# A change to a kernel

A Trainium2 kernel in raw Bass. Each change is traced through the code before it is run; then its result is given, and at the end why.

## The inputs

From the reference program:

~~~python
D_MODEL = 1024
BATCH = 1
SEQ = 128
DEPTH = 1
DEC_BATCH = 1
DEC_SEQ = 128
PAST_LEN = 128
GRID_W = 64
HEAD_DIM = 64
ATT_HEADS = 8
ATT_KV_HEADS = 2
ATT_WIDTH = ATT_HEADS * HEAD_DIM
KV_WIDTH = ATT_KV_HEADS * HEAD_DIM
RW_HEADS = 4
RW_WIDTH = RW_HEADS * HEAD_DIM
RW_DECAY_LORA = 64
RW_AAA_LORA = 64
RW_GATE_LORA = 128
RW_GN_EPS = 64e-5
HG_HEADS = 4
HG_WIDTH = HG_HEADS * HEAD_DIM
HG_CHUNK = 32
HG_F_MIN = 1e-6
MIX_WIDTH = ATT_WIDTH + RW_WIDTH + HG_WIDTH
IN_SIZES = (ATT_WIDTH, KV_WIDTH, KV_WIDTH, RW_WIDTH, RW_WIDTH, RW_WIDTH, 2 * RW_DECAY_LORA, 2 * RW_AAA_LORA, RW_GATE_LORA, HG_WIDTH, 2 * HG_WIDTH, HG_WIDTH, HG_WIDTH)
IN_WIDTH = ATT_WIDTH + 2 * KV_WIDTH + 3 * RW_WIDTH + 2 * RW_DECAY_LORA + 2 * RW_AAA_LORA + RW_GATE_LORA + 5 * HG_WIDTH
N_EXPERTS = 32
TOP_K = 4
EXPERT_FF = D_MODEL
SWIGLU_LIMIT = 7.0
SWIGLU_ALPHA = 1.702
MOE_BLOCK = 128
Q_BLOCK = 128
ROPE_THETA = 10000.0
NORM_EPS = 1e-6
~~~

The reference program's inputs, by name, type and shape:

~~~text
x_prompt: float32 [1, 128, 1024]
x_sample: float32 [1, 128, 1024]
cache_att_k: float32 [1, 1, 2, 128, 64]
cache_att_v: float32 [1, 1, 2, 128, 64]
state_rwkv: float32 [1, 1, 2, 4, 64, 64]
state_hgrn: float32 [1, 1, 2, 4, 64, 64]
c: float32 [1, 1024]
c_ctx: float32 [1024]
w_mod: float32 [1, 1024, 6144]
b_mod: float32 [1, 6144]
norm_mix_g: float32 [1, 1024]
norm_ffn_g: float32 [1, 1024]
w_in: float32 [1, 1024, 3200]
w_out: float32 [1, 1024, 1024]
att_qnorm_g: float32 [1, 64]
att_knorm_g: float32 [1, 64]
rw_w0: float32 [1, 2, 256]
rw_w2: float32 [1, 2, 64, 256]
rw_a0: float32 [1, 2, 256]
rw_a2: float32 [1, 2, 64, 256]
rw_g2: float32 [1, 128, 256]
rw_kk: float32 [1, 256]
rw_ka: float32 [1, 256]
rw_rk: float32 [1, 4, 64]
rw_gn_g: float32 [1, 256]
rw_gn_b: float32 [1, 256]
hg_lb: float32 [1, 2, 256]
hg_norm_g: float32 [1, 64]
router_w: float32 [1, 1024, 32]
router_b: float32 [1, 32]
moe_w_gu: float32 [1, 32, 1024, 2048]
moe_b_gu: float32 [1, 32, 2048]
moe_w_down: float32 [1, 32, 1024, 1024]
moe_b_down: float32 [1, 32, 1024]
final_norm_g: float32 [1024]
~~~

## The kernel

This version passes the check below. Parts that the changes do not touch are left out, as marked.

~~~python
from contextlib import ExitStack
import math
import numpy as np
import concourse.bass as bass
from concourse import mybir
F32 = mybir.dt.float32
I32 = mybir.dt.int32
U32 = mybir.dt.uint32
ALU = mybir.AluOpType
ACT = mybir.ActivationFunctionType
AX = mybir.AxisListType
P = 128
D = 1024
KC = D // P
DH = 64
FF = 1024
NE = 32
TOPK = 4
CAP = 64
NBATCH = 2 * P // CAP
EPS = 1e-6
GN_EPS = 64e-5
DECAY = math.exp(-0.5)
ALPHA, LIMIT = 1.702, 7.0
AQ, AK, AV, RR, RK, RV, RWD, RAD, RGD, HQ, HF, HI, HG, IN_W = (
    0, 512, 640, 768, 1024, 1280, 1536, 1664, 1792, 1920, 2176, 2688, 2944, 3200)
PIECES = [(768, 512), (1280, 512), (1792, 512), (2304, 512), (2816, 384), (0, 512), (512, 256)]
SLOT = 4096
NSLOT = 6
FRONT_SLOTS = 3
FRONT_RING = [(0, 1, 2, NSLOT - 1)[i % 4] for i in range(4 + len(PIECES) + 4 + 4)] + [0, 1]
FRONT_ROUNDS = [FRONT_RING.count(j) for j in range(NSLOT)]
LEVELS = [64, 32, 16, 8]
DIAG = 8
def layout(items):
    at, out = 0, {}
    for name, n in items:
        out[name] = (at, at + n)
        at += n
    return out, at
CONST, CONST_W = layout([
    ("ident", P), ("cent0", P), ("excl0", P), ("cent1", P), ("excl1", P), ("halves0", 2), ("halves1", 2),
    ("hg0", 6 * P), ("hg1", 6 * P), ("after0", P), ("after1", P),
    ("merge0", 7 * P), ("merge1", 7 * P), ("diag0", P), ("diag1", P),
    ("tri0", 2 * P), ("tri1", 2 * P), ("sel", 8 * P), ("ones", P), ("iota", (NBATCH + 1) * P), ("iota_e", NE),
    ("cos", 32), ("sin", 32)])
PARAM, PARAM_W = layout([
    ("fin_g", D), ("w0", 512), ("a0", 512), ("kk", 256), ("ka", 256), ("rk", 256), ("gn_g", 256), ("gn_b", 256),
    ("lb", 512), ("q_g", DH), ("k_g", DH), ("hg_g", DH), ("router_b", NE), ("ffn_g", D)])
def constants():
    c = np.zeros((P, CONST_W), np.float32)
    def put(name, a):
        lo, hi = CONST[name]
        c[:, lo:hi] = a.reshape(a.shape[0], -1)
    r, t = np.arange(P)[:, None], np.arange(P)[None, :]
    put("ident", (r == t) * 1.0)
    for d in range(2):
        before = (r < t) if d == 0 else (r > t)
        upto = before | (r == t)
        first = ((r < 64) if d == 0 else (r >= 64)) * np.ones((1, P), bool)
        put(f"cent{d}", upto * 1.0 - first)
        put(f"excl{d}", before * 1.0 - first)
# ... lines 63 to 84 left out
    put("sel", sel)
    put("ones", np.ones((P, P)))
    io = np.stack([np.concatenate([np.arange(CAP), np.arange(CAP)]) + b * CAP for b in range(NBATCH + 1)])
    put("iota", np.broadcast_to(io[None], (P, NBATCH + 1, P)))
    put("iota_e", np.broadcast_to(np.arange(NE)[None], (P, NE)))
# ... lines 90 to 95 left out
def psum_jobs():
# ... lines 97 to 125 left out
    jobs += [("router",), ("pos",)]
    return {name: k for k, name in enumerate(jobs)}
def build(nc, a):
    jobs = psum_jobs()
    with ExitStack() as ctx:
        def sb(name, shape, dt=F32):
            return ctx.enter_context(nc.sbuf_tensor(name, shape, dt))
        sems = {}
        def sem(name):
            if name not in sems:
                sems[name] = ctx.enter_context(nc.semaphore(name))
            return sems[name]
        ring = sb("ring", [P, NSLOT, SLOT])
        const = sb("const_sb", [P, CONST_W])
        param = sb("param_sb", [P, PARAM_W])
        proj = sb("proj", [P, 2, IN_W])
        hT_t = sb("hT", [P, 2 * D])
# ... lines 143 to 146 left out
        small = sb("small", [P, 256])
        router_w = sb("router_w_sb", [P, KC, NE])
        bank = [ctx.enter_context(nc.psum_tensor(f"bank{i}", [P, 512], F32)) for i in range(8)]
        hT = hT_t[:, :].rearrange("p (s c t) -> p s c t", s=2, c=KC)
        h = h_t[:, :].rearrange("p (s n) -> p s n", s=2)
        scratch = ring[:, FRONT_SLOTS:, :].rearrange("p a b -> p (a b)")
        def C(name):
            lo, hi = CONST[name]
            return const[:, lo:hi]
        def Pm(name):
            lo, hi = PARAM[name]
            return param[:, lo:hi]
        ident, ones = C("ident"), C("ones")
        def carve(base, items):
            offs, w = layout(items)
            assert w <= base.shape[1], (w, base.shape)
            return {n: base[:, lo:hi] for n, (lo, hi) in offs.items()}
        keep = carve(scratch, [("w2", 256), ("a2", 256), ("g2", 256), ("ck", P), ("cv", P), ("rw_st", 512), ("hg_st", 512), ("c_silu", 256),
                               ("s0", 512)])
        temp = scratch[:, 2816:]
        early = carve(temp[:, 0:2 * SLOT - 2816], [("c", 256), ("csig", 256), ("g_col", KC), ("sq", D),
                             ("modT", 512), ("s1", 2 * KC)])
        rw = carve(temp, [("th", 256), ("loraT", 384), ("kk", 256), ("W", 1024), ("sa", 1024), ("g", 256),
                          ("X", 1024), ("TL", 2048), ("AK", 2048), ("Y", 1024)])
        front = ring[:, 0:FRONT_SLOTS, :].rearrange("p a b -> p (a b)")
        hg = carve(front, [("q", 256), ("gg", 256), ("fs", 512), ("kf", 512), ("logf", 512), ("qT", 256), ("kT", 512),
                          ("qL", 3072), ("kL", 2560), ("E", 1792), ("att", 1024), ("kh", 512), ("st", 256)])
        hg_att, hg_E = hg, hg["E"]
        at = carve(temp, [("sq", 640), ("qn", 640), ("rope", 640), ("t1", 320), ("t2", 320), ("t3", 320), ("t4", 320),
                          ("qT", 512), ("kT", 256), ("S", 2048), ("PT", 2048)])
        flat = proj[:, :, :].rearrange("p s n -> p (s n)")
        gate1, scale2, shift2 = proj[:, :, RR:RR + D], proj[:, :, RR + D:RR + 2 * D], h
        moe = carve(flat, [("xe", 512), ("xeT", 512), ("glu", 512), ("sig", 512), ("lin", 512), ("act", 512),
                           ("actT", 512), ("y", 512), ("hot", 2 * CAP), ("hotg", 2 * P), ("scat", 2 * P), ("zero", 512)])
        gate2 = mix
        bias_row = param[0:1, D:D + 3 * D]
        sel_e = carve(small[:, :], [("pos", 2 * NE), ("gate", 2 * NE), ("m8", 16), ("e4", 8), ("a", 16), ("b", 16), ("c", 16),
                                    ("idxf", 8), ("d", 16), ("cnt", 1), ("cnt_i", 1), ("idx8", 16)])
        idx8 = sel_e["idx8"].bitcast(U32).rearrange("p (s k) -> p s k", s=2)
        count_i = sel_e["cnt_i"].bitcast(I32)
        one8 = hT_t[:, 0:2 * TOPK * NE].rearrange("p (s k e) -> p s k e", s=2, k=TOPK)
        logits = hT_t[:, 512:512 + 2 * NE].rearrange("p (s e) -> p s e", s=2)
        selm = hT_t[:, 640:640 + 2 * NE].rearrange("p (s e) -> p s e", s=2)
        tmp_e = hT_t[:, 768:768 + 2 * TOPK * NE].rearrange("p (s k e) -> p s k e", s=2, k=TOPK)
        pos = sel_e["pos"].rearrange("p (s e) -> p s e", s=2)
        gate = sel_e["gate"].rearrange("p (s e) -> p s e", s=2)
        full = [sem(f"bank_full{i}") for i in range(8)]
        free = [sem(f"bank_free{i}") for i in range(8)]
        ring_full = [sem(f"ring_full{i}") for i in range(NSLOT)]
        ring_used = [sem(f"ring_used{i}") for i in range(NSLOT)]
        phase = sem("phase")
        def open_bank(pe, *name):
            k = jobs[name]
            if k >= 8:
                pe.wait_ge(free[k % 8], k // 8)
            return bank[k % 8]
        def filled(ins, *name):
            ins.then_inc(full[jobs[name] % 8], 1)
        def take(eng, *name):
            k = jobs[name]
            eng.wait_ge(full[k % 8], k // 8 + 1)
            return bank[k % 8]
        def done(ins, *name):
            ins.then_inc(free[jobs[name] % 8], 1)
        class Steps:
            def __init__(self, eng, name):
                self.eng, self.sem, self.n = eng, sem(name), 0
            def __call__(self, ins):
                ins.then_inc(self.sem, 1)
                self.n += 1
                self.eng.wait_ge(self.sem, self.n)
        def end_phase(eng, k):
            eng.drain().then_inc(phase, 1)
            eng.wait_ge(phase, 3 * (k + 1))
        def bc(ap, shape, *axes):
            for ax in axes:
                ap = ap.unsqueeze(ax)
            return ap.to_broadcast(shape)
        PH_EARLY, PH_MIX, PH_AT, PH_MID, PH_ROUTE = 0, 1, 3, 5, 6
# ... lines 226 to 230 left out
        def _(sp):
            def ring_load(i, src, width):
                s = FRONT_RING[i]
                if FRONT_RING[:i].count(s):
                    sp.wait_ge(ring_used[s], FRONT_RING[:i].count(s))
                n = src.shape[1] * width
                sp.dma_start(ring[:, s, 0:n].rearrange("p (c n) -> p c n", n=width), src).then_inc(ring_full[s], 16)
            i = 0
            def mod_loads(g, js, i):
                for j in js:
                    ring_load(i, w_mod[:, 2 * j:2 * j + 2, 2048 * g:2048 * (g + 1)], 2048)
                    i += 1
                return i
            i = mod_loads(0, range(4), i)
            for n, (lo, w) in enumerate(PIECES):
                ring_load(i, w_in[:, :, lo:lo + w], w)
                i += 1
                if n < 4:
                    i = mod_loads(1 + n // 2, range(2 * (n % 2), 2 * (n % 2) + 2), i)
            sp.wait_ge(phase, 3 * PH_AT)
            sp.wait_ge(sem("hg_out"), 16)
            for j in range(2):
                ring_load(i, w_out[:, 4 * j:4 * j + 4, :], D)
                i += 1
            def expert_load(e, j):
                wgu = a["moe_w_gu"][0, bass.ds(e, 1)].rearrange("e (c p) n -> p (e c) n", p=P) if not isinstance(e, int) \
                    else a["moe_w_gu"][0, e].rearrange("(c p) n -> p c n", p=P)
                wdn = a["moe_w_down"][0, bass.ds(e, 1)].rearrange("e (c p) n -> p (e c) n", p=P) if not isinstance(e, int) \
                    else a["moe_w_down"][0, e].rearrange("(c p) n -> p c n", p=P)
                src = wgu[:, 2 * j:2 * j + 2, :] if j < 4 else wdn[:, 4 * (j - 4):4 * (j - 4) + 4, :]
                w = 2048 if j < 4 else D
                sp.dma_start(ring[:, j, :].rearrange("p (c n) -> p c n", n=w), src).then_inc(ring_full[j], 16)
            for j in range(NSLOT):
                if FRONT_ROUNDS[j]:
                    sp.wait_ge(ring_used[j], FRONT_ROUNDS[j])
                if j == FRONT_SLOTS:
                    sp.wait_ge(phase, 3 * PH_MID)
                    sp.wait_ge(sem("cache_out"), 16 * 2)
                expert_load(0, j)
            with sp.Fori(1, NE) as e:
                for j in range(NSLOT):
                    sp.wait_ge(ring_used[j], e + FRONT_ROUNDS[j])
                    expert_load(e, j)
            sp.wait_ge(sem("counted"), 1)
            need = sp.value_load(count_i[0:1, 0:1])
            with sp.If(need > CAP):
                with sp.Fori(1, NBATCH) as b:
                    with sp.Fori(0, NE) as e:
                        for j in range(NSLOT):
                            sp.wait_ge(ring_used[j], b * NE + e + FRONT_ROUNDS[j])
                            expert_load(e, j)
            sp.wait_ge(sem("y_ready"), 2)
            for s, name in enumerate(("y_prompt", "y_sample")):
                sp.dma_start(a[name][0], h[:, s, :]).then_inc(sem("y_out"), 16)
            sp.wait_ge(sem("y_out"), 32)
        @block.gpsimd
        def _(pool):
# ... lines 288 to 322 left out
                           hg_att["st"].rearrange("p (a v) -> p a v", a=4)).then_inc(sem("hg_out"), 16)
            pool.wait_ge(sem("rw_state"), 1)
            pool.dma_start(a["new_state_rwkv"][0, 0].rearrange("d h v k -> v (d h) k"),
                           rw["W"][0:DH, 0:512].rearrange("v (a k) -> v a k", a=8)).then_inc(sem("state_out"), 16)
            pool.wait_ge(sem("state_out"), 16)
            pool.wait_ge(sem("at_keys"), 1)
            pool.dma_start(a["new_att_k"][0, 0].rearrange("g t d -> t g d"),
                           at["qn"][:, 512:640].rearrange("t (g d) -> t g d", g=2)).then_inc(sem("cache_out"), 16)
            pool.dma_start(a["new_att_v"][0, 0].rearrange("g t d -> t g d"),
                           proj[:, 0, AV:AV + P].rearrange("t (g d) -> t g d", g=2)).then_inc(sem("cache_out"), 16)
            def biases(e):
                bg = a["moe_b_gu"][0, bass.ds(e, 1)] if not isinstance(e, int) else a["moe_b_gu"][0, e:e + 1]
                bd = a["moe_b_down"][0, bass.ds(e, 1)] if not isinstance(e, int) else a["moe_b_down"][0, e:e + 1]
                pool.dma_start(bias_row[:, 0:2 * FF], bg).then_inc(sem("bias_gu"), 16)
                pool.dma_start(bias_row[:, 2 * FF:3 * FF], bd).then_inc(sem("bias_down"), 16)
            pool.wait_ge(phase, 3 * (PH_ROUTE + 1))
            biases(0)
            with pool.Fori(1, NE) as e:
                pool.wait_ge(sem("bias_used"), e)
                biases(e)
            pool.wait_ge(sem("counted"), 1)
            need = pool.value_load(count_i[0:1, 0:1])
            with pool.If(need > CAP):
                with pool.Fori(1, NBATCH) as b:
                    with pool.Fori(0, NE) as e:
                        pool.wait_ge(sem("bias_used"), b * NE + e)
                        biases(e)
        @block.tensor
        def _(pe):
            ring_at = [0]
            def next_piece():
                i = ring_at[0]
                ring_at[0] += 1
                slot = FRONT_RING[i]
                pe.wait_ge(ring_full[slot], 16 * (FRONT_RING[:i].count(slot) + 1))
                return slot
            def release(*name, slots):
                pe.wait_ge(full[jobs[name] % 8], jobs[name] // 8 + 1)
                for slot in slots:
                    pe.nop().then_inc(ring_used[slot], 1)
            def modulation(g, js):
                b = open_bank(pe, "mod", g) if js[0] == 0 else bank[jobs[("mod", g)] % 8]
                for j in js:
                    s = next_piece()
                    for kc in range(2):
                        k = 2 * j + kc
                        for q in range(4):
                            mm = pe.matmul(b[32 * q:32 * q + 32, :], keep["c_silu"].rearrange("p (c m) -> p c m", m=32)[:, k],
                                           ring[:, s, kc * 2048 + q * 512:kc * 2048 + (q + 1) * 512],
                                           start=(k == 0), stop=(k == KC - 1), skip_group_check=True)
                    if j < 3:
                        mm.then_inc(ring_used[s], 1)
                if js[-1] == 3:
                    filled(mm, "mod", g)
                    release("mod", g, slots=[s])
            def transposes(name, sources):
                b = open_bank(pe, *name)
                at_col = 0
                for src in sources:
                    rows, cols = src.shape[0], 1
                    for n in src.shape[1:]:
                        cols *= n
                    last = pe.transpose(b[0:cols, at_col:at_col + rows], src, ident[0:rows, 0:rows])
                    at_col += rows
                filled(last, *name)
# ... lines 388 to 397 left out
            pe.wait_ge(sem("hT_sample"), 8)
            for n, (lo, w) in enumerate(PIECES):
                slot = next_piece()
                wv = ring[:, slot, 0:KC * w].rearrange("p (c n) -> p c n", n=w)
                for s in range(2):
                    b = open_bank(pe, "proj", n, s)
                    for c in range(KC):
                        mm = pe.matmul(b[:, 0:w], hT[:, s, c, :], wv[:, c, :], start=(c == 0), stop=(c == KC - 1))
                    filled(mm, "proj", n, s)
                release("proj", n, 1, slots=[slot])
# ... lines 408 to 412 left out
            TL = rw["TL"].rearrange("p (d x n) -> p d x n", d=2, x=4)
            T = hT_t[:, :].rearrange("p (d x a y t) -> p d x a y t", d=2, x=2, a=2, y=2)
            AR = (hT_t[:, :].rearrange("p (d x a y t) -> p x d a y t", d=2, x=2, a=2, y=2)[:, 0],
                  rw["sa"].rearrange("p (d a y t) -> p d a y t", d=2, a=2, y=2))
            LR = h_t[:, :].rearrange("p (d h y t) -> p d h y t", d=2, h=4, y=2)
            AKr = rw["AK"].rearrange("p (d h y t) -> p d h y t", d=2, h=4, y=2)
            X = rw["X"].rearrange("p (d h t) -> p d h t", d=2, h=4)
            Y = rw["Y"].rearrange("p (d h t) -> p d h t", d=2, h=4)
            W = rw["W"].rearrange("p (d h t) -> p d h t", d=2, h=4)
            Ru = rw["X"].rearrange("p (x d n) -> p x d n", x=2, d=2)
            s0 = keep["s0"].rearrange("p (a v) -> p a v", a=4)
            def rwkv_decay_inputs(s):
# ... lines 425 to 430 left out
                for d in range(2):
                    b = open_bank(pe, "rw_wa", s, d)
                    rows = slice(DH * d, DH * d + DH)
                    for x_, (bias, wt) in enumerate((("w0", "w2"), ("a0", "a2"))):
                        o = b[:, 256 * x_:256 * x_ + 256]
                        pe.matmul(o, ones[0:1, :], Pm(bias)[0:1, 256 * d:256 * d + 256], start=True, stop=False)
                        mm = pe.matmul(o, loraT[rows, x_, :], keep[wt][rows, :], start=False, stop=True)
                    filled(mm, "rw_wa", s, d)
                b = open_bank(pe, "rw_g", s)
                filled(pe.matmul(b[:, 0:256], loraT[:, 2, :], keep["g2"], start=True, stop=True), "rw_g", s)
            def rwkv_rows(s):
# ... lines 442 to 456 left out
                for d in range(2):
                    for x_, pair in enumerate(((1, 0), (3, 2))):
                        transposes(("rw_T", s, d, x_), [TL[:, d, y, P * p:P * p + P] for p in range(2) for y in pair])
            def rwkv_pairs(s):
# ... lines 461 to 559 left out
            def hgrn_pairs(s):
                for d in range(2):
                    pe.wait_ge(sem("hg_qL"), 4 * s + 2 * d + 2)
                    for q in range(2):
                        rows = slice(DH * q, DH * q + DH)
                        for lp in range(3):
                            b = open_bank(pe, "hg_att", s, d, q, lp)
                            for l in range(2 * lp, min(2 * lp + 2, 5)):
                                for p in range(2):
                                    o = b[:, 256 * (l % 2) + P * p:256 * (l % 2) + P * p + P]
                                    mm = pe.matmul(o, kL[rows, d, p, l, :], qL[rows, d, p, l, :], start=True, stop=True)
                            filled(mm, "hg_att", s, d, q, lp)
            def hgrn_out(s):
# ... lines 573 to 575 left out
                for n in range(4):
                    if s and n % 2 == 0:
                        for d in range(2):
                            pe.matmul(b[:, DH * n:DH * n + P], qL[:, d, n // 2, 5, :], hst[:, 2 * d + n // 2, :],
                                      start=(d == 0), stop=False, skip_group_check=True)
                    for d in range(2):
                        mm = pe.matmul(b[:, DH * n:DH * n + DH], att[:, d, n, :], v[:, DH * n:DH * n + DH],
                                       start=(s == 0 and d == 0), stop=(d == 1), skip_group_check=True)
                filled(mm, "hg_o", s)
                if s == 0:
# ... lines 586 to 608 left out
            def spread(v):
                g, q0 = ((1, 0), (1, 2), (2, 0), (2, 2))[v]
                for s in range(2):
                    for half in range(2):
                        b = open_bank(pe, "bc", v, s, half)
                        k = P * (2 * (q0 + half) + s)
                        filled(pe.matmul(b[:, :], C("sel")[:, k:k + P], mod_sb[:, g, :], start=True, stop=True),
                               "bc", v, s, half)
            aqT = at["qT"].rearrange("p (i t) -> p i t", i=4)
            for s in range(2):
# ... lines 619 to 623 left out
                for i in range(2 * nk):
                    g, hs = i // nk, [4 // nk * (i % nk) + j for j in range(4 // nk)]
                    b = open_bank(pe, "at_S", s, i)
                    for j, hh in enumerate(hs):
                        mm = pe.matmul(b[:, P * nk * j:P * nk * (j + 1)], aqT[DH * g:DH * g + DH, hh, :],
                                       at["kT"][DH * g:DH * g + DH, 0:P * nk], start=True, stop=True)
# ... lines 630 to 635 left out
                PT = at["PT"].rearrange("k (h b t) -> k h b t", h=8, b=2) if s else \
# ... lines 637 to 639 left out
                for hh in range(8):
                    g = hh // 4
                    vals = ([keep["cv"]] if s else []) + [proj[:, s, AV:AV + P]]
                    for j, val in enumerate(vals):
                        mm = pe.matmul(b[:, DH * hh:DH * hh + DH], PT[:, hh, j, :], val[:, DH * g:DH * g + DH],
                                       start=(j == 0), stop=(j == nk - 1))
                filled(mm, "at_o", s)
                end_phase(pe, PH_AT + s)
            for s in range(2):
                for half in range(2):
# ... lines 650 to 652 left out
            for s in range(2):
                for half in range(2):
                    b = open_bank(pe, "out", s, half)
                    for c in range(KC):
                        wv = ring[:, slots[c // 4], :].rearrange("p (c n) -> p c n", n=D)
                        mm = pe.matmul(b[:, :], hT[:, s, c, :], wv[:, c % 4, 512 * half:512 * half + 512],
                                       start=(c == 0), stop=(c == KC - 1))
                    filled(mm, "out", s, half)
            release("out", 1, 1, slots=slots)
# ... lines 662 to 669 left out
            for s in range(2):
                for c in range(KC):
                    mm = pe.matmul(b[:, NE * s:NE * s + NE], hT[:, s, c, :], router_w[:, c, :],
                                   start=(c == 0), stop=(c == KC - 1))
            filled(mm, "router")
            pe.wait_ge(sem("chosen"), 1)
            b = open_bank(pe, "pos")
            before = C("tri0")[:, 0:P]
            pe.matmul(b[:, 0:NE], before, selm[:, 0, :], start=True, stop=True)
            pe.matmul(b[:, NE:2 * NE], ones, selm[:, 0, :], start=True, stop=False)
            pe.matmul(b[:, NE:2 * NE], before, selm[:, 1, :], start=False, stop=True)
            pe.matmul(b[:, 2 * NE:3 * NE], ones, selm[:, 0, :], start=True, stop=False)
            filled(pe.matmul(b[:, 2 * NE:3 * NE], ones, selm[:, 1, :], start=False, stop=True), "pos")
            end_phase(pe, PH_ROUTE)
            acc = bank[0:4]
            b_glu, b_lin, b_down, b_misc = bank[4:8]
            pe.wait_ge(sem("moe_init"), 1)
            for b in acc:
                pe.matmul(b[:, :], moe["zero"][:, 0:P], moe["zero"], start=True, stop=False, skip_group_check=True)
            def gather():
                for s in range(2):
                    for half in range(2):
                        mm = pe.matmul(b_misc[CAP * half:CAP * half + CAP, :], moe["hot"][:, CAP * s:CAP * s + CAP],
                                       h[:, s, 512 * half:512 * half + 512], start=(s == 0), stop=(s == 1),
                                       skip_group_check=True)
                mm.then_inc(sem("xe_full"), 1)
            def turn(out, src):
                for c in range(4):
                    mm = pe.transpose(out[:, P * c:P * c + P], src[:, P * c:P * c + P], ident)
                return mm
            def scatter():
                for half in range(2):
                    for s in range(2):
                        rows = slice(CAP * half, CAP * half + CAP)
                        mm = pe.matmul(acc[2 * s + half][:, :], moe["scat"][rows, P * s:P * s + P], moe["y"][rows, :],
                                       start=False, stop=False, skip_group_check=True)
                mm.then_inc(sem("scattered"), 1)
            def expert(n):
                xT = moe["xeT"].rearrange("p (c h m) -> p c h m", c=4, h=2)
                aT = moe["actT"].rearrange("p (c h m) -> p c h m", c=4, h=2)
                pe.wait_ge(sem("xeT_sb"), n + 1)
                for j in range(4):
                    pe.wait_ge(ring_full[j], 16 * (n + 1) + 16 * FRONT_ROUNDS[j])
                    for kc in range(2):
                        k = 2 * j + kc
                        for b, o in ((b_glu, 0), (b_lin, FF)):
                            for half in range(2):
                                mm = pe.matmul(b[CAP * half:CAP * half + CAP, :], xT[:, k % 4, k // 4, :],
                                               ring[:, j, 2048 * kc + o + 512 * half:2048 * kc + o + 512 * half + 512],
                                               start=(k == 0), stop=False, skip_group_check=True)
                    mm.then_inc(ring_used[j], 1)
                    if j == 0:
                        pe.wait_ge(sem("y_sb"), n + 1)
                        pe.wait_ge(sem("scat_sb"), n + 1)
                        scatter()
                pe.wait_ge(sem("bias_gu"), 16 * (n + 1))
                for b, o in ((b_glu, 0), (b_lin, FF)):
                    for half in range(2):
                        mm = pe.matmul(b[CAP * half:CAP * half + CAP, :], ones[0:1, 0:CAP],
                                       bias_row[:, o + 512 * half:o + 512 * half + 512],
                                       start=False, stop=True, skip_group_check=True)
                mm.then_inc(sem("gu_full"), 1)
                pe.wait_ge(sem("hot_ready"), n + 2)
                gather()
                pe.wait_ge(sem("act_ready"), n + 1)
                pe.wait_ge(sem("y_sb"), n + 1)
                turn(b_down, moe["act"]).then_inc(sem("actT_full"), 1)
                pe.wait_ge(sem("xe_sb"), n + 2)
                turn(b_misc, moe["xe"]).then_inc(sem("xeT_full"), 1)
                pe.wait_ge(sem("actT_sb"), n + 1)
                for j in range(2):
                    pe.wait_ge(ring_full[4 + j], 16 * (n + 1) + 16 * FRONT_ROUNDS[4 + j])
                    for kc in range(4):
                        k = 4 * j + kc
                        for half in range(2):
                            mm = pe.matmul(b_down[CAP * half:CAP * half + CAP, :], aT[:, k % 4, k // 4, :],
                                           ring[:, 4 + j, D * kc + 512 * half:D * kc + 512 * half + 512],
                                           start=(k == 0), stop=False, skip_group_check=True)
                    mm.then_inc(ring_used[4 + j], 1)
                    if j == 0:
                        pe.wait_ge(sem("xeT_sb"), n + 2)
                        pe.wait_ge(sem("hotg_ready"), n + 1)
                        for s in range(2):
                            mm = pe.transpose(b_misc[:, P * s:P * s + P], moe["hotg"][:, P * s:P * s + P], ident)
                        mm.then_inc(sem("scat_full"), 1)
                pe.wait_ge(sem("bias_down"), 16 * (n + 1))
                for half in range(2):
                    mm = pe.matmul(b_down[CAP * half:CAP * half + CAP, :], ones[0:1, 0:CAP],
                                   bias_row[:, 2 * FF + 512 * half:2 * FF + 512 * half + 512],
                                   start=False, stop=True, skip_group_check=True)
                mm.then_inc(sem("down_full"), 1)
                pe.wait_ge(sem("down_full"), n + 1)
                pe.nop().then_inc(sem("bias_used"), 1)
            pe.wait_ge(sem("hot_ready"), 1)
            gather()
            pe.wait_ge(sem("xe_sb"), 1)
            turn(b_misc, moe["xe"]).then_inc(sem("xeT_full"), 1)
            with pe.Fori(0, NE) as e:
                expert(e)
            need = pe.value_load(count_i[0:1, 0:1])
            with pe.If(need > CAP):
                with pe.Fori(1, NBATCH) as bt:
                    with pe.Fori(0, NE) as e:
                        expert(bt * NE + e)
            pe.wait_ge(sem("last_y"), 2)
            for half in range(2):
                for s in range(2):
                    rows = slice(CAP * half, CAP * half + CAP)
                    mm = pe.matmul(acc[2 * s + half][:, :], moe["scat"][rows, P * s:P * s + P], moe["y"][rows, :],
                                   start=False, stop=True, skip_group_check=True)
            mm.then_inc(sem("acc_full"), 1)
        @block.scalar
        def _(act):
            A = act.activation
            powers = [0]
            def inverse_root(t):
                powers[0] += 1
                act.wait_ge(sem("pow_in"), powers[0])
                A(t, t, ACT.Ln).then_inc(sem("pow_ln"), 1)
                act.wait_ge(sem("pow_ln"), powers[0])
                A(t, t, ACT.Exp, scale=-0.5).then_inc(sem("pow_out"), 1)
# ... lines 791 to 808 left out
            for half in range(2):
# ... lines 810 to 815 left out
                done(act.nop(), "xT", 0, half)
            for n, (lo, w) in enumerate(PIECES):
                b = take(act, "proj", n, 0)
                done(A(proj[:, 0, lo:lo + w], b[:, 0:w], ACT.Copy), "proj", n, 0)
            end_phase(act, PH_EARLY)
            T = hT_t[:, :].rearrange("p (d x n) -> p d x n", d=2, x=2)
            TL = rw["TL"].rearrange("p (d x n) -> p d x n", d=2, x=4)
# ... lines 823 to 860 left out
            def rwkv_solve(s):
                for x_, (job, name) in enumerate((("rw_R", "rw_R_sb"), ("rw_u", "rw_u_sb"))):
                    for d in range(2):
                        b = take(act, job, s, d)
# ... lines 865 to 882 left out
            def hgrn_rows(s):
# ... lines 884 to 898 left out
                E = hg_E.rearrange("p (b n) -> p b n", b=2)
# ... lines 900 to 910 left out
            def hgrn_out(s):
                if s == 0:
                    b = take(act, "hg_after", s)
                    A(hg_att["kh"], b[:, :], ACT.Exp).then_inc(sem("hg_after_sb"), 1)
                    act.wait_ge(sem("hg_after_sb"), 1)
                    done(act.nop(), "hg_after", s)
                    b = take(act, "hg_st", s)
                    A(hg_att["st"], b[:, 0:256], ACT.Copy).then_inc(sem("hg_state"), 1)
                    act.wait_ge(sem("hg_state"), 1)
                    done(act.nop(), "hg_st", s)
                inverse_root(head_rs)
# ... lines 922 to 928 left out
            def spread(v):
                for t in range(2):
                    for half in range(2):
                        b = take(act, "bc", v, t, half)
                        done(A((gate1, shift2, scale2, gate2)[v][:, t, 512 * half:512 * half + 512], b[:, :], ACT.Copy),
                             "bc", v, t, half)
# ... lines 935 to 986 left out
            def gathered(n):
                act.wait_ge(sem("xe_full"), n)
                A(moe["xe"], bank[7][:, :], ACT.Copy).then_inc(sem("xe_sb"), 1)
            def turned(n):
                act.wait_ge(sem("xeT_full"), n)
                A(moe["xeT"], bank[7][:, :], ACT.Copy).then_inc(sem("xeT_sb"), 1)
            def expert(n):
                act.wait_ge(sem("glu_sb"), n + 1)
                A(moe["sig"], moe["glu"], ACT.Sigmoid, scale=ALPHA).then_inc(sem("sig_sb"), 1)
                gathered(n + 2)
                turned(n + 2)
                act.wait_ge(sem("scat_full"), n + 1)
                act.wait_ge(sem("scattered"), n + 1)
                A(moe["scat"], bank[7][:, 0:2 * P], ACT.Copy).then_inc(sem("scat_sb"), 1)
            gathered(1)
            turned(1)
# ... lines 1003 to 1017 left out
        def _(dve):
# ... lines 1019 to 1031 left out
            def rstd(out, ss, scale, eps):
                ts(out, ss, scale, eps, ALU.mult, ALU.add).then_inc(sem("pow_in"), 1)
                powers[0] += 1
                dve.wait_ge(sem("pow_out"), powers[0])
# ... lines 1036 to 1068 left out
            TL = rw["TL"].rearrange("p (d x n) -> p d x n", d=2, x=4)
            T = hT_t[:, :].rearrange("p (d x n) -> p d x n", d=2, x=2)
            LR = h_t[:, :].rearrange("p (d h y) -> p d h y", d=2, h=4)
            AKr = rw["AK"].rearrange("p (d h y) -> p d h y", d=2, h=4)
            X = rw["X"].rearrange("p (d h t) -> p d h t", d=2, h=4)
            Y = rw["Y"].rearrange("p (d h t) -> p d h t", d=2, h=4)
            W = rw["W"].rearrange("p (d h t) -> p d h t", d=2, h=4)
# ... lines 1076 to 1083 left out
            def by_head(ap, n=4):
                return ap.rearrange("p (h d) -> p h d", h=n)
            dve.wait_ge(sem("param_in"), 16 * 14)
            def rwkv_keys(s):
                k = proj[:, s, RK:RK + 256]
                dve.memset(h_t[:, :], 0.0)
                dve.memset(T[DH:P, :, 0, :], 0.0)
                step(dve.memset(rw["AK"], 0.0))
                step(tt(rw["kk"], k, Pm("kk"), ALU.mult))
                step(tt(t1, rw["kk"], rw["kk"], ALU.mult))
                step(dve.tensor_reduce(small8[:, 0:4], by_head(t1), AX.X, ALU.add))
                rstd(small8[:, 4:8], small8[:, 0:4], 1.0, 1e-12)
                step(tt(by_head(rw["kk"]), by_head(rw["kk"]), bc(small8[:, 4:8], [P, 4, DH], 2), ALU.mult))
# ... lines 1097 to 1132 left out
            def rwkv_pairs(s):
                for d in range(2):
# ... lines 1135 to 1147 left out
                    tt(X[:, d], X[:, d], bc(ident, [P, 4, P], 1), ALU.add)
                    tt(Y[:, d], Y[:, d], bc(ident, [P, 4, P], 1), ALU.add).then_inc(sem("rw_XY"), 1)
            def rwkv_solve(s):
                v = proj[:, s, RV:RV + 256]
# ... lines 1152 to 1193 left out
            E = hg_E.rearrange("p (b l t) -> p b l t", b=2, l=7)
# ... lines 1195 to 1263 left out
            for s in range(2):
# ... lines 1265 to 1311 left out
                done(dve.nop(), "at_o", s)
                end_phase(dve, PH_AT + s)
            for s in range(2):
                for half in range(2):
# ... lines 1316 to 1363 left out
            for s in range(2):
                step(tt(tmp_e[:, s], one8[:, s], bc(e4[:, s], [P, TOPK, NE], 2), ALU.mult))
            for s in range(2):
                step(dve.tensor_reduce(gate[:, s, :], tmp_e[:, s].rearrange("p k e -> p e k"), AX.X, ALU.add))
            b = take(dve, "pos")
            step(stt(out=pos, in0=selm, scalar=-1e4, in1=b[:, 0:2 * NE].rearrange("p (s e) -> p s e", s=2),
                     op0=ALU.mult, op1=ALU.add))
            step(ts(pos, pos, 1e4, None, ALU.add))
            step(dve.tensor_reduce(sel_e["cnt"], b[:, 2 * NE:3 * NE], AX.X, ALU.max))
            step(dve.tensor_copy(count_i[:, :], sel_e["cnt"]))
            dve.nop().then_inc(sem("counted"), 1)
            end_phase(dve, PH_ROUTE)
            dve.memset(moe["zero"], 0.0)
            dve.memset(moe["y"], 0.0).then_inc(sem("y_sb"), 1)
            dve.memset(moe["scat"], 0.0).then_inc(sem("scat_sb"), 1)
            dve.drain().then_inc(sem("moe_init"), 1)
            def cut(ap, at_, n):
                return ap[:, at_:at_ + n] if isinstance(at_, int) else ap[:, bass.ds(at_, n)]
            def one_hot(e, b):
                for s in range(2):
                    ins = ts(moe["hot"][:, CAP * s:CAP * s + CAP], cut(C("iota"), b * P, CAP), cut(pos[:, s, :], e, 1), None,
                             ALU.is_equal)
                ins.then_inc(sem("hot_ready"), 1)
            def one_hot_gated(e, b):
                for s in range(2):
                    ins = ts(moe["hotg"][:, P * s:P * s + P], cut(C("iota"), b * P, P), cut(pos[:, s, :], e, 1),
                             cut(gate[:, s, :], e, 1), ALU.is_equal, ALU.mult)
                ins.then_inc(sem("hotg_ready"), 1)
            def expert(n, e, b, e_next, b_next):
                dve.wait_ge(sem("xe_full"), n + 1)
                one_hot(e_next, b_next)
                one_hot_gated(e, b)
                dve.wait_ge(sem("gu_full"), n + 1)
                ts(moe["glu"], bank[4][:, :], LIMIT, None, ALU.min).then_inc(sem("glu_sb"), 1)
                ts(moe["lin"], bank[5][:, :], LIMIT, -LIMIT, ALU.min, ALU.max).then_inc(sem("lin_read"), 1)
                dve.wait_ge(sem("lin_read"), n + 1)
                stt(out=moe["lin"], in0=moe["lin"], scalar=1.0, in1=moe["glu"], op0=ALU.add, op1=ALU.mult) \
                    .then_inc(sem("lin_glu"), 1)
                dve.wait_ge(sem("lin_glu"), n + 1)
                dve.wait_ge(sem("sig_sb"), n + 1)
                tt(moe["act"], moe["lin"], moe["sig"], ALU.mult).then_inc(sem("act_ready"), 1)
                dve.wait_ge(sem("actT_full"), n + 1)
                dve.tensor_copy(moe["actT"], bank[6][:, :]).then_inc(sem("actT_sb"), 1)
                dve.wait_ge(sem("down_full"), n + 1)
                dve.wait_ge(sem("scattered"), n + 1)
                dve.tensor_copy(moe["y"], bank[6][:, :]).then_inc(sem("y_sb"), 1)
            one_hot(0, 0)
            with dve.Fori(0, NE - 1) as e:
                expert(e, e, 0, e + 1, 0)
            expert(NE - 1, NE - 1, 0, 0, 1)
            need = dve.value_load(count_i[0:1, 0:1])
            with dve.If(need > CAP):
                with dve.Fori(1, NBATCH) as bt:
                    with dve.Fori(0, NE - 1) as e:
                        expert(bt * NE + e, e, bt, e + 1, bt)
                    expert(bt * NE + NE - 1, NE - 1, bt, 0, bt + 1)
            dve.drain().then_inc(sem("last_y"), 1)
            dve.wait_ge(sem("acc_full"), 1)
            for s in range(2):
                for half in range(2):
                    cols = slice(512 * half, 512 * half + 512)
                    step(tt(gate2[:, s, cols], gate2[:, s, cols], bank[2 * s + half][:, :], ALU.mult))
                tt(x[:, s, :], x[:, s, :], gate2[:, s, :], ALU.add).then_inc(sem("x3"), 1)
            dve.wait_ge(sem("x3_sq"), 2)
# ... lines 1428 to 1431 left out
_INS = ['x_prompt', 'x_sample', 'cache_att_k', 'cache_att_v', 'state_rwkv', 'state_hgrn', 'c', 'c_ctx',
        'w_mod', 'b_mod', 'norm_mix_g', 'norm_ffn_g', 'w_in', 'w_out', 'att_qnorm_g', 'att_knorm_g',
        'rw_w0', 'rw_w2', 'rw_a0', 'rw_a2', 'rw_g2', 'rw_kk', 'rw_ka', 'rw_rk', 'rw_gn_g', 'rw_gn_b',
        'hg_lb', 'hg_norm_g', 'router_w', 'router_b', 'moe_w_gu', 'moe_b_gu', 'moe_w_down', 'moe_b_down', 'final_norm_g']
_OUTS = [('y_prompt', (1, 128, 1024)), ('y_sample', (1, 128, 1024)), ('new_att_k', (1, 1, 2, 128, 64)),
         ('new_att_v', (1, 1, 2, 128, 64)), ('new_state_rwkv', (1, 1, 2, 4, 64, 64)), ('new_state_hgrn', (1, 1, 2, 4, 64, 64))]
def kernel(**inputs):
# ... lines 1439 to 1441 left out
    from concourse.bass_utils import run_bass_kernel_spmd as _run
    nc = _bacc.Bacc("TRN2", target_bir_lowering=False, num_devices=1)
    arrays, aps = {}, {}
    for name in _INS + ["constants"]:
        arr = constants() if name == "constants" else _np.ascontiguousarray(inputs[name])
        arrays[f"in_{name}_dram"] = arr
        aps[name] = nc.dram_tensor(f"in_{name}_dram", arr.shape, _mybir.dt.from_np(arr.dtype), kind="ExternalInput").ap()
    for name, shape in _OUTS:
        aps[name] = nc.dram_tensor(f"out_{name}_dram", shape, _mybir.dt.float32, kind="ExternalOutput").ap()
# ... lines 1451 to 1454 left out
~~~

## The check

Each version is built for the chip and then run in the instruction-level simulator with its race detector on. The run must end, and the outputs must be finite and agree with the reference within bounds. A version can fail by a data race, a semaphore race, a deadlock, NaN or inf, wrong values, a read of memory that it has not written, or a refusal by the build. The simulator fills memory that was never written with NaN and refuses most reads of bytes that still belong to an earlier tile.

## Change 1, to the kernel above

~~~diff
--- before.py
+++ after.py
@@ -176,10 +176,13 @@
                           ("qT", 512), ("kT", 256), ("S", 2048), ("PT", 2048)])
         flat = proj[:, :, :].rearrange("p s n -> p (s n)")
         gate1, scale2, shift2 = proj[:, :, RR:RR + D], proj[:, :, RR + D:RR + 2 * D], h
+        moe_used = 8 * 512 + 2 * CAP + 4 * P
         moe = carve(flat, [("xe", 512), ("xeT", 512), ("glu", 512), ("sig", 512), ("lin", 512), ("act", 512),
-                           ("actT", 512), ("y", 512), ("hot", 2 * CAP), ("hotg", 2 * P), ("scat", 2 * P), ("zero", 512)])
+                           ("actT", 512), ("y", 512), ("hot", 2 * CAP), ("hotg", 2 * P), ("scat", 2 * P)])
         gate2 = mix
-        bias_row = param[0:1, D:D + 3 * D]
+        b_down_sb = param[0:NE, D:2 * D]
+        bias_q = param[0:97:32, 2 * D:2 * D + 512]
+        gate_t = flat[0:NE, moe_used:moe_used + 2 * P]
         sel_e = carve(small[:, :], [("pos", 2 * NE), ("gate", 2 * NE), ("m8", 16), ("e4", 8), ("a", 16), ("b", 16), ("c", 16),
                                     ("idxf", 8), ("d", 16), ("cnt", 1), ("cnt_i", 1), ("idx8", 16)])
         idx8 = sel_e["idx8"].bitcast(U32).rearrange("p (s k) -> p s k", s=2)
@@ -332,10 +335,9 @@
                            proj[:, 0, AV:AV + P].rearrange("t (g d) -> t g d", g=2)).then_inc(sem("cache_out"), 16)
             def biases(e):
                 bg = a["moe_b_gu"][0, bass.ds(e, 1)] if not isinstance(e, int) else a["moe_b_gu"][0, e:e + 1]
-                bd = a["moe_b_down"][0, bass.ds(e, 1)] if not isinstance(e, int) else a["moe_b_down"][0, e:e + 1]
-                pool.dma_start(bias_row[:, 0:2 * FF], bg).then_inc(sem("bias_gu"), 16)
-                pool.dma_start(bias_row[:, 2 * FF:3 * FF], bd).then_inc(sem("bias_down"), 16)
-            pool.wait_ge(phase, 3 * (PH_ROUTE + 1))
+                pool.dma_start(bias_q, bg.rearrange("o (q n) -> (o q) n", q=4)).then_inc(sem("bias_gu"), 16)
+            pool.wait_ge(phase, 3 * PH_AT)
+            pool.dma_start(b_down_sb, a["moe_b_down"][0]).then_inc(sem("b_down_in"), 16)
             biases(0)
             with pool.Fori(1, NE) as e:
                 pool.wait_ge(sem("bias_used"), e)
@@ -684,8 +686,9 @@
             acc = bank[0:4]
             b_glu, b_lin, b_down, b_misc = bank[4:8]
             pe.wait_ge(sem("moe_init"), 1)
-            for b in acc:
-                pe.matmul(b[:, :], moe["zero"][:, 0:P], moe["zero"], start=True, stop=False, skip_group_check=True)
+            for s in range(2):
+                mm = pe.transpose(b_down[0:NE, P * s:P * s + P], gate[:, s, :], ident)
+            mm.then_inc(sem("gateT_full"), 1)
             def gather():
                 for s in range(2):
                     for half in range(2):
@@ -698,8 +701,8 @@
                     mm = pe.transpose(out[:, P * c:P * c + P], src[:, P * c:P * c + P], ident)
                 return mm
             def scatter():
-                for half in range(2):
-                    for s in range(2):
+                for s in range(2):
+                    for half in range(2):
                         rows = slice(CAP * half, CAP * half + CAP)
                         mm = pe.matmul(acc[2 * s + half][:, :], moe["scat"][rows, P * s:P * s + P], moe["y"][rows, :],
                                        start=False, stop=False, skip_group_check=True)
@@ -708,6 +711,13 @@
                 xT = moe["xeT"].rearrange("p (c h m) -> p c h m", c=4, h=2)
                 aT = moe["actT"].rearrange("p (c h m) -> p c h m", c=4, h=2)
                 pe.wait_ge(sem("xeT_sb"), n + 1)
+                pe.wait_ge(sem("bias_gu"), 16 * (n + 1))
+                for q, b in enumerate((b_glu, b_glu, b_lin, b_lin)):
+                    half = q % 2
+                    mm = pe.matmul(b[CAP * half:CAP * half + CAP, :], ones[32 * q:32 * q + 1, 0:CAP],
+                                   param[32 * q:32 * q + 1, 2 * D:2 * D + 512],
+                                   start=True, stop=False, skip_group_check=True)
+                mm.then_inc(sem("bias_used"), 1)
                 for j in range(4):
                     pe.wait_ge(ring_full[j], 16 * (n + 1) + 16 * FRONT_ROUNDS[j])
                     for kc in range(2):
@@ -716,23 +726,14 @@
                             for half in range(2):
                                 mm = pe.matmul(b[CAP * half:CAP * half + CAP, :], xT[:, k % 4, k // 4, :],
                                                ring[:, j, 2048 * kc + o + 512 * half:2048 * kc + o + 512 * half + 512],
-                                               start=(k == 0), stop=False, skip_group_check=True)
+                                               start=False, stop=(k == KC - 1), skip_group_check=True)
                     mm.then_inc(ring_used[j], 1)
-                    if j == 0:
-                        pe.wait_ge(sem("y_sb"), n + 1)
-                        pe.wait_ge(sem("scat_sb"), n + 1)
-                        scatter()
-                pe.wait_ge(sem("bias_gu"), 16 * (n + 1))
-                for b, o in ((b_glu, 0), (b_lin, FF)):
-                    for half in range(2):
-                        mm = pe.matmul(b[CAP * half:CAP * half + CAP, :], ones[0:1, 0:CAP],
-                                       bias_row[:, o + 512 * half:o + 512 * half + 512],
-                                       start=False, stop=True, skip_group_check=True)
-                mm.then_inc(sem("gu_full"), 1)
                 pe.wait_ge(sem("hot_ready"), n + 2)
                 gather()
+                pe.wait_ge(sem("y_sb"), n + 1)
+                pe.wait_ge(sem("scat_sb"), n + 1)
+                scatter()
                 pe.wait_ge(sem("act_ready"), n + 1)
-                pe.wait_ge(sem("y_sb"), n + 1)
                 turn(b_down, moe["act"]).then_inc(sem("actT_full"), 1)
                 pe.wait_ge(sem("xe_sb"), n + 2)
                 turn(b_misc, moe["xe"]).then_inc(sem("xeT_full"), 1)
@@ -744,7 +745,7 @@
                         for half in range(2):
                             mm = pe.matmul(b_down[CAP * half:CAP * half + CAP, :], aT[:, k % 4, k // 4, :],
                                            ring[:, 4 + j, D * kc + 512 * half:D * kc + 512 * half + 512],
-                                           start=(k == 0), stop=False, skip_group_check=True)
+                                           start=(k == 0), stop=(k == KC - 1), skip_group_check=True)
                     mm.then_inc(ring_used[4 + j], 1)
                     if j == 0:
                         pe.wait_ge(sem("xeT_sb"), n + 2)
@@ -752,16 +753,14 @@
                         for s in range(2):
                             mm = pe.transpose(b_misc[:, P * s:P * s + P], moe["hotg"][:, P * s:P * s + P], ident)
                         mm.then_inc(sem("scat_full"), 1)
-                pe.wait_ge(sem("bias_down"), 16 * (n + 1))
-                for half in range(2):
-                    mm = pe.matmul(b_down[CAP * half:CAP * half + CAP, :], ones[0:1, 0:CAP],
-                                   bias_row[:, 2 * FF + 512 * half:2 * FF + 512 * half + 512],
-                                   start=False, stop=True, skip_group_check=True)
-                mm.then_inc(sem("down_full"), 1)
-                pe.wait_ge(sem("down_full"), n + 1)
-                pe.nop().then_inc(sem("bias_used"), 1)
             pe.wait_ge(sem("hot_ready"), 1)
             gather()
+            pe.wait_ge(sem("gateT_sb"), 1)
+            pe.wait_ge(sem("b_down_in"), 16)
+            for s in range(2):
+                for half in range(2):
+                    pe.matmul(acc[2 * s + half][:, :], gate_t[:, P * s:P * s + P], b_down_sb[:, 512 * half:512 * half + 512],
+                              start=True, stop=False, skip_group_check=True)
             pe.wait_ge(sem("xe_sb"), 1)
             turn(b_misc, moe["xe"]).then_inc(sem("xeT_full"), 1)
             with pe.Fori(0, NE) as e:
@@ -1373,7 +1372,6 @@
             step(dve.tensor_copy(count_i[:, :], sel_e["cnt"]))
             dve.nop().then_inc(sem("counted"), 1)
             end_phase(dve, PH_ROUTE)
-            dve.memset(moe["zero"], 0.0)
             dve.memset(moe["y"], 0.0).then_inc(sem("y_sb"), 1)
             dve.memset(moe["scat"], 0.0).then_inc(sem("scat_sb"), 1)
             dve.drain().then_inc(sem("moe_init"), 1)
@@ -1393,7 +1391,7 @@
                 dve.wait_ge(sem("xe_full"), n + 1)
                 one_hot(e_next, b_next)
                 one_hot_gated(e, b)
-                dve.wait_ge(sem("gu_full"), n + 1)
+                dve.wait_ge(ring_used[3], n + 1 + FRONT_ROUNDS[3])
                 ts(moe["glu"], bank[4][:, :], LIMIT, None, ALU.min).then_inc(sem("glu_sb"), 1)
                 ts(moe["lin"], bank[5][:, :], LIMIT, -LIMIT, ALU.min, ALU.max).then_inc(sem("lin_read"), 1)
                 dve.wait_ge(sem("lin_read"), n + 1)
@@ -1404,10 +1402,12 @@
                 tt(moe["act"], moe["lin"], moe["sig"], ALU.mult).then_inc(sem("act_ready"), 1)
                 dve.wait_ge(sem("actT_full"), n + 1)
                 dve.tensor_copy(moe["actT"], bank[6][:, :]).then_inc(sem("actT_sb"), 1)
-                dve.wait_ge(sem("down_full"), n + 1)
+                dve.wait_ge(ring_used[5], n + 1 + FRONT_ROUNDS[5])
                 dve.wait_ge(sem("scattered"), n + 1)
                 dve.tensor_copy(moe["y"], bank[6][:, :]).then_inc(sem("y_sb"), 1)
             one_hot(0, 0)
+            dve.wait_ge(sem("gateT_full"), 1)
+            dve.tensor_copy(gate_t, bank[6][0:NE, 0:2 * P]).then_inc(sem("gateT_sb"), 1)
             with dve.Fori(0, NE - 1) as e:
                 expert(e, e, 0, e + 1, 0)
             expert(NE - 1, NE - 1, 0, 0, 1)
~~~

### Trace

**Step 1. Hunks in order.**
- Carve: `zero` goes; `moe_used` = 4096 + 128 + 512 = 4736. New are `b_down_sb` = param rows 0–31, columns 1024–2047; `bias_q` = param rows 0, 32, 64, 96, columns 2048–2559; `gate_t` = flat rows 0–31, columns 4736–4991.
- Pool: the biases become one DMA per expert into `bias_q` on `bias_gu`; `b_down_sb` is loaded once on `b_down_in`; the wait drops from 21 to 9.
- PE setup: the zero matmuls on `acc` go; `gate` is transposed into bank 6, `gateT_full`.
- `scatter` swaps its loops.
- PE `expert`: bias matmuls with start=True come first and increment `bias_used`; k matmuls accumulate; `scatter` with its `y_sb` and `scat_sb` waits moves from j == 0 to after `gather()`; `gu_full`, `bias_down`, `down_full` go.
- PE before the loop: four matmuls `gate_t` × `b_down_sb` into `acc`.
- DVE: no `zero` memset; waits on `ring_used[3]` and `ring_used[5]`; a copy of bank 6 to `gate_t`.

**Step 2. Are the param bytes dead at phase 9?** The layout puts w0 at 1024, a0 at 1536, kk at 2048, ka at 2304 and rk at 2560. So `b_down_sb` covers w0 and a0, and `bias_q` covers kk and ka. `3 * PH_AT` = 9 means that PE, ACT and DVE have each drained phases 0, 1 and 2, the early phase and both mix phases. Printed reads of those names, `Pm(bias)[0:1, ...]` and `Pm("kk")`, are in rwkv functions. Parts of these functions are left out, but attention uses other columns in what is printed. `eng.drain().then_inc(phase, 1)` closes this.

**Step 3. Does `bias_q` reach the right partitions and banks?** The source [1, 2048] becomes [4, 512]: q0 and q1 are the glu halves, q2 and q3 the lin halves. The destination steps 32 partitions in its leading dim, and the Trainium skill's warning about DMA partition steps concerns later dims. The matmuls read `param[32 * q:32 * q + 1, ...]` with `ones[32 * q:...]`, K = 1, starting at 0, 32, 64, 96: legal row positions. Halves write partitions 0–63 or 64–127, so each start=True clears its own two quadrants. All 512 columns are then set, and the k matmuls with start=False add.

Reuse of the buffer: `mm.then_inc(sem("bias_used"), 1)` sits on the fourth bias matmul, and matmuls complete in program order, so all four reads are over. Pool waits `bias_used >= e`. Trips e = 1, 16 and 31 overwrite after experts 0, 15 and 30. Sound.

**Step 4. `gate_t` and `acc`.** `gate[:, s, :]` is [128, 32], transposed to [32, 128] at bank 6 columns 0–127 and 128–255. DVE waits `gateT_full`, copies 256 columns, and raises `gateT_sb`; PE waits that and `b_down_in >= 16`. Columns 4736–4991 follow `scat`, which ends at 4736, and 4991 < 6400. The old gate1 bytes there predate the routing phase's end. Each `acc` bank gets 128 × 512 with start=True, so later start=False scatters add. The value, the sum over experts of gate times b_down, equals what the gated scatter of a biased y gave, since `hotg` multiplies by the same `gate`. No missing write.

**Step 5. Do the replacement waits mean the same?** The front ring is 19 entries cycling over 0, 1, 2, 5, then 0, 1: counts are 6, 6, 5, 0, 0, 4. DVE waits `ring_used[3] >= n + 1`, raised by the last j = 3 matmul, which is also the last write to banks 4 and 5. It waits `ring_used[5] >= n + 5`, raised by the last down matmul; for n = 0 that is 5, for n = 31 it is 36. PE alone raises these, in order. The hotg transposes come earlier in PE order, so the next `one_hot_gated` write is covered too.

**Step 6. Did the removed j == 0 block protect anything else?** Before, PE waited `scat_sb >= n + 1` ahead of `scatter()`, hence ahead of `gather()`. Now the order is: `hot_ready >= n + 2`, `gather()`, `y_sb`, `scat_sb`, `scatter()`. `gather` writes `b_misc`, bank 7, all 128 partitions and 512 columns. ACT reads the same bank in `A(moe["scat"], bank[7][:, 0:2 * P], ACT.Copy).then_inc(sem("scat_sb"), 1)`. Is the copy of expert n − 1 ordered before the gather of expert n?

Take n = 1. In expert 0 PE transposes hotg into bank 7 and raises `scat_full` to 1. ACT, after `scat_full >= 1` and `scattered >= 1`, copies bank 7 and raises `scat_sb` from 1 (memset) to 2. PE in expert 1 waits, before gather:
- `xeT_sb >= 2`: raised by `turned(2)`, which ACT runs before the scat copy;
- `bias_gu >= 32`: Pool, which follows PE's `bias_used`;
- `ring_full[0..3]`: SP, which follows PE's `ring_used`;
- `hot_ready >= 3`: DVE at the start of its expert 1.

The last could carry an order through DVE. DVE's expert 0 waits `xe_full`, `ring_used[3]`, `lin_read`, `lin_glu`, `sig_sb >= 1`, `actT_full`, `ring_used[5]`, `scattered >= 1`; expert 1 waits `xe_full >= 2`. Only `sig_sb` comes from ACT, and that is the first instruction of ACT's expert 0. None follows the scat copy. The first wait covering it, `scat_sb >= 2`, stands after the gather.

So PE's write and ACT's read of bank 7 are unordered. Trips 2 to 31 repeat it. For n = 0 no copy precedes, since `xeT_sb >= 1` covers `turned(1)`. The two columns ranges overlap as well as the bank, and the Trainium skill says that two engines on one bank and quadrant collide without arbitration.

**Step 7. Remaining places.** Deadlock: scatter n needs `y_sb` n + 1 from DVE expert n − 1 and `scat_sb` n + 1 from ACT expert n − 1; both need only PE work of expert n − 1. ACT expert n needs `scattered` n + 1, issued after gather and before the turns. No cycle. Bank 6: `turn(b_down, ...)` still follows `y_sb >= n + 1`, and for n = 0 `gateT_sb`. The swapped scatter order still writes four distinct banks.

**Step 8. Weighing.** The bias and gate rewrite holds in values and waits. The one fault is gather of expert n against ACT's scat copy of expert n − 1 on bank 7. Timing gives ACT a long lead, since dozens of matmuls lie between, so numbers would likely survive; but no semaphore orders the pair, and a race detector should report it at expert 1. The forecast is a data race, with a build refusal of the stepped partition slice a small residue.

Verdict before the run: it fails with a data race (chance of passing: 8 in 100).

### Result

The version failed with a data race.

~~~text
PsumBankConflict: PSUM bank conflict (core 0): PE WRITE(bank7) and the earlier Activation READ(bank7) both use PSUM bank 7, partitions 0-31, and nothing orders them: the earlier instruction is Activation instruction #174 and engine PE is only synchronized with Activation instructions through #173.
Prior Instruction I-2468 : ACT Activation wait:S[scattered]>=R[Activation_tmp_2456] out=[dt.float32@proj_set+4480:[[6400, 128], [1, 256]]] in=[dt.float32@bank7_set:[[512, 128], [1, 256]], 0, 1, 0] func=ActivationFunctionType.Copy  update:S[scat_sb]++1
Current Instruction I-1856 :  PE Matmult wait:S[hot_ready]>=R[PE_tmp_1853] out=[dt.float32@bank7_set:[[512, 64], [1, 512]]] in=[dt.float32@h_nat_set:[[2048, 128], [1, 512]], dt.float32@proj_set+4096:[[6400, 128], [1, 64]]] start_tensor_calc=True stop_tensor_calc=False tile_size=(128, 64) tile_position=(0, 0) 
~~~

## Trying a fix

Step 6 found this fault: PE I-1856 is `gather()` writing bank 7, and Activation #174 (I-2468) is the `scat` copy that raises `scat_sb`. A repair can put `scat_sb >= n + 1` before `gather()`; `y_sb` guards nothing there and can stay behind it.

~~~diff
--- before.py
+++ after.py
@@ -730,7 +730,7 @@
                     mm.then_inc(ring_used[j], 1)
                 pe.wait_ge(sem("hot_ready"), n + 2)
+                pe.wait_ge(sem("scat_sb"), n + 1)
                 gather()
                 pe.wait_ge(sem("y_sb"), n + 1)
-                pe.wait_ge(sem("scat_sb"), n + 1)
                 scatter()
                 pe.wait_ge(sem("act_ready"), n + 1)
~~~

The wait now counts the copy of expert n - 1 before the gather writes bank 7, and still precedes `scatter()`. ACT's copy needs only `scat_full` and `scattered` from PE's expert n - 1, so no cycle arises. Counts are unchanged, with the memset supplying the first. The run stopped at expert 1, so a later fault in the bias or gate rewrite could still show, but its waits and values hold on reading. Chance of passing: 90 in 100.

The patched version passed the check.

The run confirms that `gather()` after `scat_sb >= n + 1` passes in the simulator; the patched version was not run on a chip. It cures the fault and gives up only the unsafe overlap of the gather with ACT's copy; `scatter()` stays where the change put it. The forecast's "needs only `scat_full` and `scattered`" is false: ACT's order also puts waits on `glu_sb`, `xe_full` and `xeT_full` first, without a cycle.

## Why change 1 failed

Accesses by two engines to one PSUM bank and quadrant must be ordered. The message reports a pair that nothing orders, and the Trainium skill's PSUM page says that the chip does not arbitrate but raises an error and corrupts data on overlap. Before the change, the wait inside `if j == 0:` preceded `gather()` and protected the copy. Harm on a chip is therefore possible; whether the two overlap in time was not run.

The trace in hindsight. The forecast was right, and step 6 decided it by listing the waits ahead of the gather. The ring counts 6, 6, 5, 0, 0, 4 and the columns 4736 to 4991 recount correctly. Step 2 rested partly on a left-out reader of ka. The patched version keeps that load, the `bias_q` slice and the bias-first accumulation, and it passed, so under the simulator those doubts are closed. Step 7's "both need only PE work of expert n − 1" leaves out the waits between ACT and DVE, on `glu_sb` and `sig_sb`; they close no cycle, so its conclusion stands. Step 8's remark that "numbers would likely survive" was not tested.

To carry over. When a block holding semaphore waits is moved later on an engine, check each instruction it now follows for memory or PSUM banks that those waits also protected, and not only the instruction they were written beside.
